# A change to a kernel

A Trainium2 kernel in raw Bass. Each change is traced through the code before it is run; then its result is given, and at the end why.

## The inputs

From the reference program:

~~~python
D_MODEL = 1024
BATCH = 1
SEQ = 512
DEPTH = 1
PLE_DIM = 256
HEAD_DIM = 64
D_CONF = 3 * D_MODEL // 8
D_SHORT = 3 * D_MODEL // 8
D_POOL = D_MODEL - D_CONF - D_SHORT
D_IN = 2 * D_CONF + 3 * D_SHORT + D_POOL
IN_SPLITS = tuple(int(v) for v in np.cumsum([D_CONF, D_CONF, D_SHORT, D_SHORT, D_SHORT]))
CONF_KERNEL = 31
SHORT_KERNEL = 3
POOL_WINDOWS = (2, 4, 8, 16)
N_POOL_GROUPS = len(POOL_WINDOWS)
POOL_GROUP = D_POOL // N_POOL_GROUPS
N_EXPERTS = 32
TOP_K = 4
D_EXPERT = D_MODEL
SWIGLU_LIMIT = 7.0
SWIGLU_ALPHA = 1.702
MOE_BLOCK = 128
LN_EPS = 1e-5
DEEPNORM_ALPHA = float((2 * DEPTH) ** 0.25)
DEEPNORM_BETA = float((8 * DEPTH) ** -0.25)
CTX_LEN = 256
GRID_W = 64
CHUNK = 64
EPS = 1e-6
A_HEADS = 8
A_DK = 128
A_DV = 128
A_CONV = 3
B_HEADS = 8
B_DK = 128
B_DV = 128
P_HEADS = 8
P_NKEYS = 128
P_EXPERTS = P_NKEYS * P_NKEYS
P_TOPK = 16
P_DQ = 128
P_BLOCK = 128
A_QKV = A_HEADS * (2 * A_DK + A_DV)
A_GATE = A_HEADS * A_DV
A_AB = 4 * A_HEADS
def setup_inputs(seed=0):
    out = dict(first_inputs(seed))
    for name, value in second_inputs(seed + 1).items():
        if name != "x":
            out[name + "_2"] = value
    return out
def setup_inputs(seed=0):
    import zlib
    import numpy as np
    out = dict(_drawn_inputs(seed))
    spreads = {}
    factors = {'conv_a_b': 3.426,
     'ln_a_b': 4.742,
     'router_b': 3.22,
     'b_gate_up': 8.0,
     'b_down': 6.585,
     'ln2_b': 2.712,
     'ctx_2': 6.857,
     'c_ctx_2': 8.0,
     'b_ada_2': 4.49,
     'norm1_w_2': 8.0,
     'a_log_2': 3.041,
     'gdn_norm_w_2': 8.0,
     'lb_logits_2': 8.0,
     'hg_norm_w_2': 8.0,
     'norm2_w_2': 8.0,
     'w_query_2': 8.0,
     'sub_keys_2': 8.0,
     'expert_u_2': 8.0,
     'expert_v_2': 8.0,
     'final_norm_w_2': 2.96}
    for name, (base, spread) in spreads.items():
        noise = np.random.default_rng([zlib.crc32(name.encode()), seed]).standard_normal(out[name].shape)
        drawn = base * np.exp(spread * noise) if base else spread * noise
        out[name] = __import__('jax').numpy.asarray(drawn.astype(out[name].dtype))
    for name, factor in factors.items():
        out[name] = (out[name] * factor).astype(out[name].dtype)
    return out
~~~

## The kernel

This version passes the check below. Parts that the changes do not touch are left out, as marked.

~~~python
from contextlib import ExitStack
import concourse.bass as bass
import numpy as np
from concourse import mybir
F32 = mybir.dt.float32
F32R = mybir.dt.float32r
U32 = mybir.dt.uint32
I32 = mybir.dt.int32
ACT = mybir.ActivationFunctionType
ALU = mybir.AluOpType
AX = mybir.AxisListType
P = 128
D = 1024
DC = D // P
# ... lines 15 to 22 left out
        self.eng, self.sem = eng, sem
        self.base, self.i, self.per, self.n = 0, 0, 0, 0
# ... lines 25 to 34 left out
        o.base, o.n = o.base + o.n, 0
# ... lines 36 to 49 left out
        o.base, o.i, o.per, o.n = o.base + n * o.per, 0, 0, 0
def need(eng, sem, value):
    if not isinstance(value, int) or value > 0:
        eng.wait_ge(sem, value)
# ... lines 54 to 60 left out
class Scope:
# ... lines 62 to 70 left out
    def sb(self, name, shape, dt=F32):
        return self.ctx.enter_context(self.nc.sbuf_tensor(f"{self.phase}_{name}", shape, dt))
    def ps(self, name, shape):
        return self.ctx.enter_context(self.nc.psum_tensor(f"{self.phase}_{name}", shape, F32))
    def sem(self, name):
        self.sems.append(self.nc.alloc_semaphore(f"{self.phase}_{name}"))
        return self.sems[-1]
    def block(self):
        return self.ctx.enter_context(self.nc.Block())
class Projection:
# ... lines 81 to 94 left out
    def loads(self, eng, after=None):
# ... lines 96 to 104 left out
    def multiply(self, pe):
        def body(i):
            for n in range(self.SLOTS):
                if self.split:
                    pe.wait_ge(self.low_made, i * self.SLOTS + n + 1)
                else:
                    pe.wait_ge(self.loaded[n], 16 * (i + 1))
                need(pe, self.taken, i * self.SLOTS + n - 1)
                for c in range(self.chunks):
                    for part, (out, x) in enumerate(zip(self.psum[n % 2], self.moving(c))):
                        flags = dict(start=c == 0, stop=c == self.chunks - 1)
                        if self.split:
                            last = split_matmul(pe, out, (self.high[:, n, c], self.low[:, n, c]), x, **flags)
                        else:
                            last = pe.matmul(out, self.slots[:, n, c], x, **flags)
                last.then_inc(self.products, 1)
        rounds(pe, self.tiles // self.SLOTS, body)
# ... lines 122 to 129 left out
    def take(self, eng, copy):
        def body(i):
            for n in range(self.SLOTS):
                eng.wait_ge(self.products, i * self.SLOTS + n + 1)
                copy(i, n, self.psum[n % 2]).then_inc(self.taken, 1)
        rounds(eng, self.tiles // self.SLOTS, body)
class Marks:
    def __init__(self, sem, names):
        self.sem, self.names, self.done, self.waited = sem, names, 0, {}
# ... lines 139 to 143 left out
    def after(self, eng, name, h):
        value = h * len(self.names) + self.names.index(name) + 1
        if h >= 0 and value > self.waited.get(eng.engine, 0):
            self.waited[eng.engine] = value
            eng.wait_ge(self.sem, value)
class Steps:
    def __init__(self, sem, names):
        self.sem, self.names, self.at = sem, names, 0
# ... lines 152 to 156 left out
    def after(self, eng, name, i):
        here = i is ROUND["now"] or isinstance(i, int) and i == ROUND["now"]
        count = self.names.index(name) + 1
        reach = count if here else count - len(self.names)
        if reach <= ROUND["waited"].get(id(self), -10 ** 6) or isinstance(i, int) and i < 0:
            return
        ROUND["waited"][id(self)] = reach
        eng.wait_ge(self.sem, i * len(self.names) + count)
# ... lines 165 to 171 left out
ADA_COLS, ADA_FIRST, ADA_ALL = 512, 4, 12
class Modulation:
    def __init__(self, s, w, blocks, bank, turn, silu_c, mod, b_ada, two, ready):
        self.w, self.blocks, self.bank, self.turn, self.ready = w, blocks, bank, turn, ready
        self.silu_c, self.mod, self.b_ada, self.two = silu_c, mod, b_ada, two
        self.slots = [s.sb(f"ada_w{n}", [P, DC, ADA_COLS]) for n in range(2)]
        self.rows = s.sb("ada_rows", [2, len(blocks), ADA_COLS])
        self.loaded = [s.sem(f"ada_w_loaded{n}") for n in range(2)]
        self.products, self.taken, self.turned, self.added = (s.sem(f"ada_{n}") for n in ("products", "taken", "turned", "added"))
    def load(self, sp, i):
        need(sp, self.products, i - 1)
        sp.dma_start(self.slots[i % 2][:], self.w[self.blocks[i]]).then_inc(self.loaded[i % 2], 16)
    def multiply(self, pe, i):
        pe.wait_ge(self.ready, 1)
        pe.wait_ge(self.loaded[i % 2], 16 * (i // 2 + 1))
        need(pe, self.taken, i)
        for c in range(DC):
            last = pe.matmul(self.bank[0:2, :], self.silu_c[:, c], self.slots[i % 2][:, c], start=c == 0, stop=c == DC - 1)
        last.then_inc(self.products, 1)
    def take(self, act, i):
        act.wait_ge(self.products, i + 1)
        act.activation(self.rows[:, i], self.bank[0:2, :], ACT.Copy).then_inc(self.taken, 1)
    def turn_all(self, pe):
        pe.wait_ge(self.taken, len(self.blocks))
        for i in range(len(self.blocks)):
            for j in range(ADA_COLS // P):
                n = i * ADA_COLS // P + j
                last = pe.transpose(self.turn[:, 2 * n:2 * n + 2], self.rows[:, i, j * P:(j + 1) * P], self.two[0:2, :])
        last.then_inc(self.turned, 1)
    def add(self, v):
        n = len(self.blocks) * ADA_COLS // P
        v.wait_ge(self.turned, 1)
        v.tensor_tensor(self.mod[:], self.turn[:, 0:2 * n].rearrange("p (n q) -> p n q", q=2),
                        self.b_ada[:].unsqueeze(2).to_broadcast([P, n, 2]), ALU.add).then_inc(self.added, 1)
def mixer_phase(nc, d):
    ORDER = (0, 3, 1, 4, 2, 5, 15, 16, 9, 12, 10, 13, 11, 14, 6, 7, 8)
    SLOTS = 4
    with Scope(nc, "mix") as s:
# ... lines 210 to 227 left out
        two, eps = s.sb("two", [P, 2]), s.sb("eps", [P, 1])
        cs = s.sb("cs", [P, 2, DC])
        silu_c = s.sb("silu_c", [P, DC, 2])
        mod = s.sb("mod", [P, ADA_FIRST * 4, 2])
        b_ada = s.sb("b_ada", [P, ADA_FIRST * 4])
# ... lines 233 to 235 left out
        bank = [s.ps(f"bank{n}", [P, SEQ]) for n in range(8)]
# ... lines 237 to 243 left out
        ada = Modulation(s, d["w_ada_2"], range(ADA_FIRST), bank[6], bank[7], silu_c, mod, b_ada, two, silu_made)
# ... lines 245 to 249 left out
        def _(v):
# ... lines 251 to 282 left out
            for g, w in enumerate(WINDOWS):
# ... lines 284 to 289 left out
                scaled = o.mark(v.tensor_scalar(sq[part, m], psums[part, m, dst, body], 1.0 / w, None, ALU.mult))
                tap(2, 17 + 4 * g)
                tap(2, 18 + 4 * g)
                v.wait_ge(dve, scaled)
# ... lines 294 to 337 left out
        def _(sp):
# ... lines 339 to 357 left out
            sp.wait_ge(ada.added, 1)
            sp.dma_start(d["mod"][:, 0:ADA_FIRST * 4], mod[:]).then_inc(mod_stored, 16)
# ... lines 360 to 362 left out
        def _(pool):
# ... lines 364 to 374 left out
            pool.memset(eps[:], LN_EPS).then_inc(zeroed, 1)
            pool.memset(two[:], 0.0).then_inc(zeroed, 1)
# ... lines 377 to 385 left out
            pool.affine_select(out=two[:], in_=two[:], compare_op=ALU.not_equal, fill=1.0, base=0,
                               pattern=[[-1, 2]], channel_multiplier=1).then_inc(zeroed, 1)
# ... lines 388 to 396 left out
        def _(pe):
# ... lines 398 to 423 left out
            def mean_of(c):
                pe.wait_ge(dve, at["added"] + c + 1)
                return pe.matmul(bank[2][:], ones_d[:], z[:, c], start=c == 0, stop=c == DC - 1)
            for n in range(DC):
                pe.wait_ge(out_loaded[n % SLOTS], 16 * (n // SLOTS + 1))
                if n > 1:
                    pe.wait_ge(dve, at["added"] + n - 1)
# ... lines 431 to 447 left out
        def _(act):
# ... lines 449 to 455 left out
            def root(bank, sem):
                act.activation(stat[:, 0], bank, ACT.Ln, bias=eps[:]).then_inc(sem, 1)
                act.wait_ge(sem, 1)
                act.activation(stat[:, 1], stat[:, 0], ACT.Exp, scale=-0.5).then_inc(sem, 1)
            for n in range(IN):
                evict(n)
                if n == 6:
                    act.wait_ge(loads, 16 * SMALL)
                    act.activation(silu_c[:], cs[:].rearrange("p q c -> p c q"), ACT.Silu).then_inc(silu_made, 1)
# ... lines 465 to 491 left out
def route_phase(nc, d):
    with Scope(nc, "route") as s:
# ... lines 494 to 503 left out
        before = s.sb("before", [P, P])
# ... lines 505 to 531 left out
        gbank = [s.ps(f"gate_bank{n}", [P, 512]) for n in range(2)]
        pbank = [s.ps(f"proj_bank{n}", [P, 512]) for n in range(2)]
# ... lines 534 to 617 left out
        def _(sp):
            sp.dma_start(hT[:], d["hT"].rearrange("(c p) t -> p c t", p=P)).then_inc(h_loaded, 16)
            sp.dma_start(rw[:], d["router_w"]).then_inc(r_loaded, 16)
            sp.dma_start(rb[:], d["router_b"].to_broadcast([P, EXPERTS])).then_inc(r_loaded, 16)
# ... lines 622 to 633 left out
        def _(pool):
# ... lines 635 to 637 left out
            pool.iota(lane[:], [[1, EXPERTS]], base=0, channel_multiplier=0,
                      allow_small_or_imprecise_dtypes=True).then_inc(built, 1)
            pool.iota(lo_base[:], [[P, EXPERTS]], base=0, channel_multiplier=0,
                      allow_small_or_imprecise_dtypes=True).then_inc(built, 1)
            pool.iota(blocks[:], [[1, SPILL]], base=0, channel_multiplier=0,
                      allow_small_or_imprecise_dtypes=True).then_inc(built, 1)
            pool.wait_ge(consts, 2)
            pool.affine_select(out=ident[:], in_=ident[:], compare_op=ALU.not_equal, fill=1.0, base=0,
                               pattern=[[-1, P]], channel_multiplier=1).then_inc(consts, 1)
            pool.affine_select(out=before[:], in_=before[:], compare_op=ALU.is_gt, fill=0.0, base=0,
                               pattern=[[1, P]], channel_multiplier=-1).then_inc(consts, 1)
# ... lines 649 to 707 left out
def expert_phase(nc, d):
    UNIT = 2 * D
    with Scope(nc, "moe") as s:
# ... lines 711 to 726 left out
        gu = [[s.ps(f"gate_bank{h}", [P, 512]), s.ps(f"up_bank{h}", [P, 512])] for h in range(HALVES)]
        down = [s.ps(f"down_bank{q}", [P, 512]) for q in range(2)]
        swap = [s.ps(f"swap_bank{q}", [P, 512]) for q in range(2)]
# ... lines 730 to 738 left out
        made, bias_cut = s.sem("consts_made"), s.sem("bias_cut")
# ... lines 740 to 804 left out
        def _(pool):
            pool.memset(ident[:], 0.0).then_inc(made, 1)
            pool.wait_ge(made, 1)
            pool.affine_select(out=ident[:], in_=ident[:], compare_op=ALU.not_equal, fill=1.0, base=0,
                               pattern=[[-1, P]], channel_multiplier=1).then_inc(made, 1)
# ... lines 810 to 905 left out
        def _(act):
# ... lines 907 to 922 left out
            def swished(i, h):
                act.wait_ge(gate_made, 2 * i + (h + 1))
                need(act, act_made, 2 * (i - 1) + (h + 1))
                act.activation(swish[:, h], gate[:, h], ACT.Silu, scale=SWISH).then_inc(swish_made, 1)
# ... lines 927 to 1070 left out
def combine_phase(nc, d):
    with Scope(nc, "combine") as s:
# ... lines 1073 to 1082 left out
        xT = s.sb("xT", [P, DC, SEQ + CTX])
        sq = s.sb("sq", [P, 2, SEQ + CTX])
# ... lines 1085 to 1094 stand in the diff
        sumx, sumc = s.ps("sum_tokens", [P, SEQ]), s.ps("sum_context", [P, CTX])
        small, rest_loaded, ctx_loaded, dest_loaded = (s.sem(n) for n in (
            "small_loaded", "rest_loaded", "context_loaded", "dest_loaded"))
# ... lines 1098 to 1106 stand in the diff
        @block.vector
        def _(v):
            o = Order(v, dve)
            v.wait_ge(small, 64)
            o.link(v.tensor_scalar(scale[:], mod[:, DC:2 * DC], 1.0, None, ALU.add))
# ... lines 1112 to 1133 left out
                                ALU.mult, ALU.add).then_inc(taken, 1)
            v.wait_ge(rooted, 4)
# ... lines 1136 to 1142 stand in the diff
            sp.dma_start(acc[:], d["rest"].rearrange("(t p) c -> p t c", p=P)).then_inc(rest_loaded, 16)
            sp.dma_start(gates[:], d["gates"]).then_inc(small, 16)
            sp.dma_start(ln2[:], d["ln2"]).then_inc(small, 16)
# ... lines 1146 to 1174 stand in the diff
            for t in range(TT):
                for k in range(TOP):
                    pool.indirect_dma_start(out=got[:, t, k], out_offset=None, in_=d["expert_rows"],
# ... lines 1178 to 1186 stand in the diff
                for t in range(TT):
                    last = pe.transpose(bank[c % 2][:, t * P:(t + 1) * P], acc[:, t, c * P:(c + 1) * P], ident[:])
                last.then_inc(swapped, 1)
            for c in range(DC):
# ... lines 1191 to 1210 stand in the diff
                act.activation(sq[:, c % 2], xT[:, c], ACT.Square).then_inc(squared, 1)
            act.wait_ge(swapped, 2 * DC)
            act.activation(root[:, 0:SEQ], sumx[:], ACT.Ln, scale=1.0 / D, bias=eps[:]).then_inc(rooted, 1)
            act.activation(root[:, SEQ:], sumc[:], ACT.Ln, scale=1.0 / D, bias=eps[:]).then_inc(rooted, 1)
            act.wait_ge(rooted, 3)
            act.activation(root[:], root[:], ACT.Exp, scale=-0.5).then_inc(rooted, 1)
            for c in range(DC):
# ... lines 1218 to 1225 stand in the diff
BOTH, ONLY = 5 * HEADS, 6 * HEADS
Z_K, Z_V, Z_FF, Z_FB, Z_I, Z_Q, Z_GA, Z_QB, Z_GB, Z_MA, Z_MB = (HEADS * n for n in range(11))
# ... lines 1228 to 1230 left out
def input_phase(nc, d):
    with Scope(nc, "zin") as s:
# ... lines 1233 to 1238 left out
        bank = [[s.ps(f"tokens{n}", [P, SEQ]), s.ps(f"context{n}", [P, CTX])] for n in range(2)]
        abank = s.ps("ab_bank", [P, TOK // P, AB])
# ... lines 1241 to 1243 left out
        both = Projection(s, "both", d["w_in_2"], 0, BOTH, lambda c: [(hi[:, c, part], lo[:, c, part]) for part in (slice(0, SEQ), slice(SEQ, TOK))],
                          [[b[0][:], b[1][:]] for b in bank], split=True)
        only = Projection(s, "only", d["w_in_2"], BOTH, ONLY, lambda c: [(hi[:, c, 0:SEQ], lo[:, c, 0:SEQ])], [[b[0][:]] for b in bank], split=True)
# ... lines 1247 to 1278 left out
        def _(pe):
# ... lines 1280 to 1286 left out
            both.multiply(pe)
            pe.wait_ge(both.taken, BOTH)
            only.multiply(pe)
# ... lines 1290 to 1309 left out
NB = TOK // P
# ... lines 1311 to 1323 left out
def delta_phase(nc, d):
# ... lines 1325 to 1328 left out
    with Scope(nc, "gdn") as s:
# ... lines 1330 to 1359 left out
        eps = s.sb("eps", [P, 1])
        t_bank, ut_bank = s.ps("t_bank", [P, 4, P]), s.ps("ut_bank", [P, 4, P])
        u_bank = [s.ps(f"u_bank{n}", [P, 4, P]) for n in range(2)]
        out, chain, pre_banks = s.ps("out", [P, SEQ]), s.ps("chain", [P, 4, P]), s.ps("pre_banks", [P, 8, P])
# ... lines 1364 to 1366 left out
        small, made, stored, pre_v, pre_a, pre_t, grow_stored = (s.sem(n) for n in (
            "small_loaded", "made", "stored", "setup_dve", "setup_act", "setup_pe", "grow_stored"))
# ... lines 1369 to 1394 left out
        b3 = lambda a, n=NB: a.unsqueeze(1).to_broadcast([P, n, P])
        c3 = lambda a, n=NB: a.unsqueeze(2).to_broadcast([P, n, P])
# ... lines 1397 to 1400 left out
        def level_mask(r, l, g):
            if g == 1:
                return lv[:, r:r + 2, l].unsqueeze(2).to_broadcast([P, 2, 2, P]).bitcast(U32)
            return lv[:, r + g // 2, l].unsqueeze(1).to_broadcast([P, 4, P]).bitcast(U32)
        head = lambda h: 0 <= h < HEADS
# ... lines 1406 to 1408 left out
        def _(sp):
            for dst, src in ((ab[:], d["ab"]), (alog[:], d["a_log_2"].to_broadcast([P, 2 * HEADS])),
                             (dtb[:], d["dt_bias_2"].to_broadcast([P, 2 * HEADS])), (cw[:], d["conv_w_2"]),
# ... lines 1412 to 1422 left out
            def load_grow(h):
                VP.after(sp, "dif_b", h - 1)
                AM.after(sp, "er_b", h - 1)
                for r in dirs:
                    sp.dma_start(grow[r][:].rearrange("p b t -> p (b t)"),
                                 d["grow"][h + r * HEADS:h + r * HEADS + 1, :].to_broadcast([P, TOK])).then_inc(loaded["grow"], 16)
# ... lines 1429 to 1450 left out
        def _(pool):
# ... lines 1452 to 1458 left out
            pool.affine_select(out=ident[:], in_=ident[:], compare_op=ALU.not_equal, fill=1.0, base=0,
                               pattern=[[-1, P]], channel_multiplier=1).then_inc(made, 1)
            for r, sign in enumerate((1, -1)):
                pool.affine_select(out=seen[r][:], in_=seen[r][:], compare_op=ALU.is_ge, fill=0.0, base=0,
                                   pattern=[[sign, P]], channel_multiplier=-sign).then_inc(made, 1)
                pool.affine_select(out=hide[r][:], in_=hide[r][:], compare_op=ALU.is_gt, fill=BIG, base=0,
                                   pattern=[[-sign, P]], channel_multiplier=sign).then_inc(made, 1)
                pool.affine_select(out=hidet[r][:], in_=hidet[r][:], compare_op=ALU.is_ge, fill=-BIG, base=0,
                                   pattern=[[sign, P]], channel_multiplier=-sign).then_inc(made, 1)
# ... lines 1468 to 1471 left out
            pool.memset(eps[:], RMS_EPS).then_inc(made, 1)
        @block.scalar
        def _(act):
# ... lines 1475 to 1488 left out
            def silu(h, n):
# ... lines 1490 to 1495 left out
                AP.mark(f"s{n}", h, act.activation(z[:], c[:], ACT.Silu))
# ... lines 1497 to 1500 left out
            def root_k(h):
                TP.after(act, "sumk", h)
                AP.mark("lnk", h, act.activation(rk[:], pre_flat[:, 0:WIDE], ACT.Ln, bias=eps[:]))
                AP.after(act, "lnk", h)
                AP.mark("rk", h, act.activation(rk[:], rk[:], ACT.Exp, scale=-0.5))
            def root_q(h):
                TP.after(act, "sumq", h)
                AP.mark("lnq", h, act.activation(rq[:], pre_flat[:, 0:SEQ], ACT.Ln, bias=eps[:]))
                AP.after(act, "lnq", h)
                AP.mark("rq", h, act.activation(rq[:], rq[:], ACT.Exp, scale=-0.5))
            def take(name, h, dst, n=NB):
                TP.after(act, {"ktok": "tk", "vtok": "tv", "mt_f": "tm_f", "mt_b": "tm_b"}.get(name, name), h)
                if name == "kk":
                    VP.after(act, "kkb_b", h - 1)
                elif name == "kq":
                    VM.after(act, "pt_b", h - 1)
                elif name == "vtok":
                    VM.after(act, "vb_b", h - 1)
                elif name == "ktok":
                    VM.after(act, "kd_b", h - 2)
                else:
                    TL.after(act, f"t{LAST}_2", h - 2)
                    VP.after(act, f"xta_{name[-1]}", h - 2)
                AP.mark(name, h, act.activation(dst, pre_banks[:, 0:n], ACT.Copy))
# ... lines 1525 to 1547 left out
            def gates(h):
                act.wait_ge(loaded["g"], 16 * (h + 1))
                VE.after(act, "o2", h - 1)
                AS.mark("gate", h, act.activation(gate[:], zg[:], ACT.Silu))
# ... lines 1552 to 1555 left out
            def root_out(h):
                TE.after(act, "sumsq", h)
                AE.mark("lno", h, act.activation(ro[:], pre_flat[:, 0:SEQ], ACT.Ln, bias=eps[:], scale=1.0 / P))
                AE.after(act, "lno", h)
                AE.mark("ro", h, act.activation(ro[:], ro[:], ACT.Exp, scale=-0.5))
            for p in PERIODS:
                n, lev, ahead = p + 1, head(p), head(p + 1)
                for l in LV:
# ... lines 1564 to 1574 left out
                    if l == 5 and ahead:
                        take("kq", n, kq[:], NBX)
# ... lines 1577 to 1585 left out
                    if l == 4 and ahead:
                        take("ktok", n, ktok[n % 2][:])
                    if l == 5 and ahead:
                        take("vtok", n, vtok[:])
                    if l == 6 and ahead:
                        take("mt_f", n, mt[n % 2][:, half(0)])
# ... lines 1592 to 1599 left out
                    if l == 4 and ahead:
                        take("kk", n, kk[:])
                        decay(n, 0)
                    if l == 6 and ahead:
                        take("mt_b", n, mt[n % 2][:, half(1)])
# ... lines 1605 to 1782 left out
        def _(ve):
            s_ = Order(ve, pre_v)
            ve.wait_ge(small, 96)
            s_.link(ve.tensor_tensor(sp1[:], ab[:, :, 0:2 * HEADS], dtb[:].unsqueeze(1).to_broadcast([P, NB, 2 * HEADS]), ALU.add))
# ... lines 1787 to 1791 left out
            s_.link(ve.tensor_tensor(sp1[:], sp1[:], alog[:].unsqueeze(1).to_broadcast([P, NB, 2 * HEADS]), ALU.mult))
# ... lines 1793 to 2004 left out
def scan_phase(nc, d):
# ... lines 2006 to 2012 left out
    with Scope(nc, "gla") as s:
# ... lines 2014 to 2028 left out
        lbl = s.sb("lb_logits", [P, 2, HEADS])
        lb, oml, lbm1 = (s.sb(n, [P, HEADS]) for n in ("lb", "oml", "lbm1"))
# ... lines 2031 to 2040 stand in the diff
        VG = Marks(s.sem("dve_gates"), ["k_f", "k_b"] + [f"{n}_{r}" for r in R for n in ("bc", "dm", "dl")])
        VS = Marks(s.sem("dve_scan"), [f"{n}_{r}" for r in R for n in ("kd", "ke", "qe")]
                   + [n for r in R for n in [f"pt_{r}", f"qd_{r}"] + steps(r)])
        VE = Marks(s.sem("dve_end"), ["o1", "o2"])
        AG = Marks(s.sem("act_gates"), ["sg_f", "sg_b", "q", "lf_f", "lf_b", "v0", "v1"])
# ... lines 2046 to 2055 left out
        head = lambda h: 0 <= h < HEADS
        PERIODS = range(-1, HEADS + 2)
        @block.sync
        def _(sp):
            sp.dma_start(lbl[:], d["lb_logits_2"]).then_inc(small, 16)
            sp.dma_start(nw[:], d["hg_norm_w_2"]).then_inc(small, 16)
            def load_f(h):
                for r in dirs:
                    AG.after(sp, f"sg_{R[r]}", h - 1)
                    sp.dma_start(fz[r][:], d["zT"][h + (Z_FF, Z_FB)[r]]).then_inc(loaded[f"f{r}"], 16)
            def load_qi(h):
                AG.after(sp, "q", h - 1)
                sp.dma_start(qz[:], d["zT"][h + Z_QB, :, 0:SEQ]).then_inc(loaded["q"], 16)
                TG.after(sp, "tv1", h - 1)
                sp.dma_start(iz[:], d["zT"][h + Z_I]).then_inc(loaded["i"], 16)
# ... lines 2071 to 2079 stand in the diff
                    sp.dma_start(d["obT"][p - 2], o2[:]).then_inc(stored, 16)
# ... lines 2081 to 2088 stand in the diff
            pool.memset(ident[:], 0.0).then_inc(made, 1)
            pool.memset(ones[:], 1.0 / P).then_inc(made, 1)
# ... lines 2091 to 2093 left out
            pool.memset(eps[:], RMS_EPS).then_inc(made, 1)
            pool.wait_ge(made, 6)
            pool.affine_select(out=ident[:], in_=ident[:], compare_op=ALU.not_equal, fill=1.0, base=0,
                               pattern=[[-1, P]], channel_multiplier=1).then_inc(made, 1)
            pool.memset(keep[:].rearrange("p (c n) -> p c n", n=CHUNK)[:, :, 0:1], 0.0).then_inc(made, 1)
            for r, sign in enumerate((1, -1)):
                pool.affine_select(out=mask[r][:], in_=mask[r][:], compare_op=ALU.is_ge, fill=0.0, base=0,
                                   pattern=[[sign, P]], channel_multiplier=-sign).then_inc(made, 1)
# ... lines 2102 to 2109 left out
            pool.wait_ge(gates_cleared, 16 * PEER_KEYS // 4)
        @block.scalar
# ... lines 2112 to 2117 stand in the diff
                    act.wait_ge(loaded[f"f{r}"], 16 * (h + 1))
                    VG.after(act, f"k_{R[r]}", h - 1)
                    AG.after(act, f"lf_{R[r]}", h - 1)
                    AG.mark(f"sg_{R[r]}", h, act.activation(sg[r][:], fz[r][:], ACT.Sigmoid))
                act.wait_ge(loaded["q"], 16 * (h + 1))
                VS.after(act, "qd_b", h - 2)
                AG.mark("q", h, act.activation(q[h % 2][:], qz[:], ACT.Silu))
            def values(h):
                TO.after(act, "out", h - 2)
                for n, (a, b) in enumerate(spans):
                    TG.after(act, f"tv{n}", h)
                    AG.mark(f"v{n}", h, act.activation(v[h % 2][:, a:b], tr[n][:, 0:b - a], ACT.Copy))
            def logs(h):
                act.wait_ge(lbs, 3)
                for r in dirs:
                    VG.after(act, f"bc_{R[r]}", h - 1)
                    AG.after(act, f"sg_{R[r]}", h)
                    AG.mark(f"lf_{R[r]}", h, act.activation(lf[r][:], sg[r][:], ACT.Ln, scale=oml[:, h:h + 1], bias=lb[:, h:h + 1]))
# ... lines 2136 to 2156 left out
            def keys(h, r):
                for n, (a, b) in enumerate(spans):
                    TS.after(act, f"tk{n}_{R[r]}", h)
                    TS.after(act, f"kv1_{R[r]}", h - 1)
                    AS.mark(f"kdt{n}_{R[r]}", h, act.activation(kdt[r][:, a:b], tr[n][:, 0:b - a], ACT.Copy))
# ... lines 2162 to 2167 left out
            def gates(h):
                act.wait_ge(loaded["g"], 16 * (h + 1))
                VE.after(act, "o2", h - 1)
                AN.mark("gate", h, act.activation(gate[:], gz[:], ACT.Silu))
            def log_out(h):
                TO.after(act, "sumsq", h)
                VE.after(act, "o1", h - 1)
                AN.mark("lno", h, act.activation(inv[:], ssb[:], ACT.Ln, scale=DK_SCALE ** 2, bias=eps[:]))
# ... lines 2176 to 2197 left out
        def _(pe):
            pe.wait_ge(made, 12)
            pe.wait_ge(lbs, 7)
            def turn_keys(h, r):
                VS.after(pe, f"kd_{R[r]}", h)
                for n, (a, b) in enumerate(spans):
                    if r:
                        AS.after(pe, f"kdt{n}_f", h)
                    else:
                        AG.after(pe, f"v{n}", h)
                    for c in range(a, b):
                        last = pe.transpose(tr[n][:, c - a], kd[r][:, c * P:(c + 1) * P], ident[:])
                    TS.mark(f"tk{n}_{R[r]}", h, last)
            def turn_values(h):
                pe.wait_ge(loaded["i"], 16 * (h + 1))
                for n, (a, b) in enumerate(spans):
                    AS.after(pe, f"kdt{n}_b", h - 1)
                    for c in range(a, b):
                        last = pe.transpose(tr[n][:, c - a], iz[:, c * P:(c + 1) * P], ident[:])
# ... lines 2217 to 2229 left out
            def updates(h, r):
                x = R[r]
                AS.after(pe, f"kdt1_{x}", h)
                AG.after(pe, "v1", h)
# ... lines 2234 to 2255 left out
                TO.mark("out", h, last)
            def sums(h):
# ... lines 2258 to 2263 stand in the diff
                    scores(p, 0)
                    updates(p, 0)
                    turn_keys(p, 1)
                    scores(p, 1)
                if head(p + 1):
# ... lines 2269 to 2275 stand in the diff
            ve.wait_ge(small, 32)
            ve.tensor_tensor(lb[:], lbl[:, 0], lbl[:, 1], ALU.subtract).then_inc(lbs, 1)
# ... lines 2278 to 2286 left out
            def lengths(h):
                for r in dirs:
                    AG.after(ve, f"sg_{R[r]}", h)
                    VS.after(ve, f"kd_{R[r]}", h - 1)
                    VG.mark(f"k_{R[r]}", h, ve.tensor_scalar(k[r][:], sg[r][:], lbm1[:, h:h + 1], oml[:, h:h + 1], ALU.mult, ALU.add))
            def sums_of_logs(h, r):
                x = R[r]
                order = (lambda a: a[:]) if r == 0 else (lambda a: a[:, ::-1])
                AG.after(ve, f"lf_{x}", h)
# ... lines 2296 to 2300 left out
                VG.mark(f"dm_{x}", h, ve.tensor_tensor(by_chunk(dm[r][:]), b[:, 0:NX],
                                                       b[:, 0:NX, mid[r]:mid[r] + 1].to_broadcast([P, NX, CHUNK]), ALU.subtract))
                VG.mark(f"dl_{x}", h, ve.tensor_tensor(by_chunk(dl[r][:]), b[:, :, end[r]:end[r] + 1].to_broadcast([P, NCH, CHUNK]),
                                                       b, ALU.subtract))
            def decayed(h, r):
# ... lines 2306 to 2314 left out
                AG.after(ve, "q", h)
                VS.mark(f"qe_{x}", h, ve.tensor_tensor(qe[r][:], q[h % 2][:], e1[r][:], ALU.mult))
            def visible(h, r):
# ... lines 2318 to 2320 left out
                VS.mark(f"pt_{x}", h, ve.copy_predicated(pt[r][:], mask[r][:].unsqueeze(1).to_broadcast([P, 4, P]).bitcast(U32), ptb[:]))
# ... lines 2322 to 2346 left out
            for p in PERIODS:
# ... lines 2348 to 2360 left out
                    sums_of_logs(p + 1, 0)
                if head(p):
# ... lines 2363 to 2368 stand in the diff
    with Scope(nc, "merge") as s:
        mh, ml = (s.sb(n, [P, DC, SEQ], F32R) for n in ("oa_high", "oa_low"))
# ... lines 2371 to 2373 left out
        part = s.sb("part", [P, 2, SEQ])
        sq = s.sb("sq", [P, 2, SEQ])
        root = s.sb("root", [P, SEQ])
        mod, w2, scale = s.sb("mod", [P, 6 * DC, 2]), s.sb("w2", [P, DC]), s.sb("scale", [P, DC])
        ones, ident, eps = s.sb("ones", [P, P]), s.sb("ident", [P, P]), s.sb("eps", [P, 1])
        oa, ob, t = x3, x2, mg[:, 0:DC]
        bank = [s.ps(f"bank{n}", [P, SEQ]) for n in range(4)]
        turn = [s.ps(f"turn{n}", [P, SEQ]) for n in range(2)]
        total = s.ps("total", [P, SEQ])
# ... lines 2383 to 2385 left out
        names = ("x2_loaded", "small_loaded", "made", "sigs", "w_high", "w_low", "products", "taken", "oa_high", "oa_low", "ob_high", "ob_low",
                 "merged", "merged_high", "merged_low", "scale_made", "squared", "summed", "rooted", "scaled", "t_made", "t_high", "t_low",
                 "turned", "tok_made", "stored")
        (x2_l, small, made, sigs, w_high, w_low, products, taken, oa_high, oa_low, ob_high, ob_low, merged, merged_high, merged_low,
         scale_made, squared, summed, rooted, scaled, t_made, t_high, t_low, turned, tok_made, stored) = (s.sem(n) for n in names)
        block = s.block()
        @block.vector
        def _(v):
# ... lines 2394 to 2404 left out
            v.tensor_scalar(scale[:], mod[:, SC2:SC2 + DC, 0], 1.0, None, ALU.add).then_inc(scale_made, 1)
# ... lines 2406 to 2425 left out
            for n in range(DC):
                k = 2 * DC + n
                v.wait_ge(products, k + 1)
                v.scalar_tensor_tensor(x3[:, n], bank[k % 4][:], mod[:, G1 + n, 0:1], x2[:, n], ALU.mult, ALU.add).then_inc(taken, 1)
# ... lines 2430 to 2434 left out
            for c in range(DC):
                v.scalar_tensor_tensor(t[:, c], x3[:, c], scale[:, c:c + 1], root[:], ALU.mult, ALU.mult).then_inc(scaled, 1)
# ... lines 2437 to 2443 left out
        def _(sp):
            def load(k):
                need(sp, w_low, k - SLOTS + 1)
                w = d[("w_pa_2", "w_pb_2", "w_o_2")[k // DC]][k % DC]
                sp.dma_start(raw[:, k % SLOTS], w.rearrange("p c e -> p (c e)")).then_inc(w_l[k % SLOTS], 16)
            load(0)
            for n in range(4):
                sp.dma_start(oa[:, 2 * n:2 * n + 2], d["oaT"][2 * n:2 * n + 2].rearrange("h p t -> p h t")).then_inc(oa_l[n], 16)
            load(1)
            sp.dma_start(mg[:, 0:DC], d["zT"][Z_MA:Z_MA + DC, :, 0:SEQ].rearrange("h p t -> p h t")).then_inc(mg_l[0], 16)
            load(2)
            load(3)
            sp.dma_start(mod[:], d["mod"]).then_inc(small, 16)
            sp.dma_start(w2[:], d["norm2_w_2"]).then_inc(small, 16)
            sp.dma_start(ob[:], d["obT"].rearrange("h p t -> p h t")).then_inc(ob_l, 16)
            load(4)
            sp.dma_start(mg[:, DC:2 * DC], d["zT"][Z_MB:Z_MB + DC, :, 0:SEQ].rearrange("h p t -> p h t")).then_inc(mg_l[1], 16)
            for k in range(5, 12):
                load(k)
            sp.wait_ge(ob_low, DC)
            sp.dma_start(x2[:], d["x2T"]).then_inc(x2_l, 16)
            for k in range(12, TILES):
                load(k)
# ... lines 2467 to 2470 left out
        def _(pool):
            pool.memset(ones[:], 1.0).then_inc(made, 1)
            pool.memset(eps[:], RMS_EPS).then_inc(made, 1)
            pool.memset(ident[:], 0.0).then_inc(made, 1)
            pool.wait_ge(made, 3)
            pool.affine_select(out=ident[:], in_=ident[:], compare_op=ALU.not_equal, fill=1.0, base=0,
                               pattern=[[-1, P]], channel_multiplier=1).then_inc(made, 1)
# ... lines 2478 to 2504 left out
        def _(act):
# ... lines 2506 to 2544 left out
            act.activation(root[:], total[:], ACT.Ln, scale=1.0 / D, bias=eps[:]).then_inc(rooted, 1)
            act.wait_ge(rooted, 1)
            act.activation(root[:], root[:], ACT.Exp, scale=-0.5).then_inc(rooted, 1)
            for c in range(DC):
                act.wait_ge(scaled, c + 1)
                act.activation(t[:, c], t[:, c], ACT.Identity, bias=mod[:, SH2 + c, 0:1]).then_inc(t_made, 1)
# ... lines 2551 to 2559 left out
def peer_phase(nc, d, th, tl, tok):
# ... lines 2561 to 2564 left out
    with Scope(nc, "peer") as s:
# ... lines 2566 to 2581 left out
        tick, eps = s.sb("tick", [P, 1]), s.sb("eps", [P, 1])
# ... lines 2583 to 2588 left out
        mod, wf = s.sb("mod", [P, 6 * DC, 2]), s.sb("wf", [P, DC])
# ... lines 2590 to 2604 left out
        bank = [s.ps(f"bank{n}", [P, SEQ]) for n in range(8)]
# ... lines 2606 to 2631 left out
        head = lambda h: slice(h * TOPK, (h + 1) * TOPK)
# ... lines 2633 to 2637 left out
        def _(v):
# ... lines 2639 to 2648 left out
            for h in range(HEADS):
# ... lines 2650 to 2669 left out
                for t in range(TT):
                    V.mark(f"cand{t}", h, v.tensor_tensor(cand[:, t].rearrange("p (a b) -> p a b", b=TOPK),
                                                          top[:, t, 0].unsqueeze(2).to_broadcast([P, TOPK, TOPK]),
                                                          top[:, t, 1].unsqueeze(1).to_broadcast([P, TOPK, TOPK]), ALU.add))
# ... lines 2674 to 2697 left out
                for c, key in enumerate((key1, key2)):
                    V.after(v, "topf", h)
                    wide = [P, TT * TOPK, TOPK]
                    V.mark(f"is{c}", h, v.tensor_tensor(is_at[:, c], posf[:, c].rearrange("p t k -> p (t k)").unsqueeze(2).to_broadcast(wide),
                                                        ramp[:].unsqueeze(1).to_broadcast(wide), ALU.is_equal))
                    V.after(v, f"is{c}", h)
                    four = is_at[:, c].rearrange("p (t k) a -> p t k a", t=TT)
                    V.mark(f"at{c}", h, v.tensor_tensor(four, four, topf[:, :, c].unsqueeze(2).to_broadcast([P, TT, TOPK, TOPK]), ALU.mult))
# ... lines 2706 to 2713 left out
                V.mark("cell", h, v.scalar_tensor_tensor(cell[:, :, head(h)], pair[:, 0:TD, head(h)], float(DENSE),
                                                         token[:, 0:TD].unsqueeze(2).to_broadcast([P, TD, TOPK]), ALU.mult, ALU.add))
                V.mark("expert", h, v.tensor_copy(expert[:, head(h)], pair[:, TD, head(h)]))
                V.mark("gates", h, v.tensor_tensor(gate[:, :, head(h)], eg[:], esum[:].unsqueeze(2).to_broadcast([P, TT, TOPK]), ALU.mult))
                low(h * PER + 12)
                if h:
# ... lines 2720 to 2722 left out
                    for t in range(TD):
                        D2.mark(f"same{t}", h - 1, v.tensor_tensor(same, pair[:, t, 0:h * TOPK].unsqueeze(1).to_broadcast(past),
                                                                   pair[:, t, head(h)].unsqueeze(2).to_broadcast(past), ALU.is_equal))
                        D2.after(v, f"same{t}", h - 1)
                        D2.mark(f"their{t}", h - 1, v.tensor_tensor(same, same, gate[:, t, 0:h * TOPK].unsqueeze(1).to_broadcast(past), ALU.mult))
# ... lines 2728 to 2798 left out
            for c in range(DC):
                o.mark(v.scalar_tensor_tensor(x3[:, c], bank[c][:], mod[:, G2 + c, 0:1], x3[:, c], ALU.mult, ALU.add))
# ... lines 2801 to 2805 left out
        def _(sp):
# ... lines 2807 to 2810 left out
            def load(k):
                need(sp, cut_low, k - 3)
                sp.dma_start(raw[:, k % 4], source(k)).then_inc(unit_l[k % 4], 16)
# ... lines 2814 to 2822 left out
            for k in range(LAST):
# ... lines 2824 to 2827 left out
                load(k)
# ... lines 2829 to 2834 left out
                if k == VBASE + 8:
                    V.after(sp, "gates", HEADS - 1)
                    sp.dma_start(x3, d["x3T"]).then_inc(x_l, 16)
                    sp.dma_start(mod[:], d["mod"]).then_inc(small, 16)
# ... lines 2839 to 2844 left out
        def _(pool):
            pool.memset(ident[:], 0.0).then_inc(made, 1)
            pool.iota(ramp[:], [[1, TOPK]], base=0, channel_multiplier=0, allow_small_or_imprecise_dtypes=True).then_inc(made, 1)
            pool.iota(token[:], [[P, TT]], base=0, channel_multiplier=1, allow_small_or_imprecise_dtypes=True).then_inc(made, 1)
            pool.memset(tick[:], 0.0).then_inc(made, 1)
            pool.memset(ones[:], 1.0).then_inc(made, 1)
            pool.memset(eps[:], RMS_EPS).then_inc(made, 1)
            pool.wait_ge(made, 6)
            pool.affine_select(out=ident[:], in_=ident[:], compare_op=ALU.not_equal, fill=1.0, base=0,
                               pattern=[[-1, P]], channel_multiplier=1).then_inc(made, 1)
            cells = d["gate_matrix"].rearrange("m e t -> (m e t)").unsqueeze(1)
# ... lines 2856 to 2925 left out
        def _(act):
# ... lines 2927 to 2930 left out
            def take(k):
                act.wait_ge(products, k + 1)
                if is_query(k):
                    T.after(act, "scores", k // PER - 1)
                    act.activation(qs[:, k % PER], bank[k % 4][:], ACT.Copy).then_inc(taken, 1)
                else:
                    m = u_tile(k)
                    need(act, hid_stored[m % 2], 16 * (m // 2))
                    act.activation(gel[:, m % 2], bank[k % 4][:, 0:DENSE], ACT.Gelu).then_inc(taken, 1)
# ... lines 2940 to 2981 left out
            act.activation(root, bank[0][:], ACT.Ln, scale=1.0 / D, bias=eps[:]).then_inc(rooted, 1)
# ... lines 2983 to 3056 left out
~~~

## The check

Each version is built for the chip and then run in the instruction-level simulator with its race detector on. The run must end, and the outputs must be finite and agree with the reference within bounds. A version can fail by a data race, a semaphore race, a deadlock, NaN or inf, wrong values, a read of memory that it has not written, or a refusal by the build. The simulator fills memory that was never written with NaN and refuses most reads of bytes that still belong to an earlier tile.

## Change 1, to the kernel above

~~~diff
--- before.py
+++ after.py
@@ -1085,10 +1085,7 @@
         hT = s.sb("hT", [P, DC, SEQ + CTX])
         root = s.sb("root", [P, SEQ + CTX])
         mod = s.sb("mod", [P, 2 * DC, 2])
-        late = s.sb("late_mod", [P, 4 * DC, 2])
-        b_ada = s.sb("b_ada", [P, 4 * DC])
-        cs, silu_c = s.sb("cs", [P, 2, DC]), s.sb("silu_c", [P, DC, 2])
-        two, eps = s.sb("two", [P, 2]), s.sb("eps", [P, 1])
+        eps = s.sb("eps", [P, 1])
         w1 = s.sb("w1", [P, DC])
         scale = s.sb("scale", [P, DC, 2])
         bank = [s.ps(f"bank{n}", [P, 512]) for n in range(2)]
@@ -1098,9 +1095,7 @@
         gathered = [s.sem(f"rows_gathered{t}") for t in range(TT)]
         made, dve, rooted, swapped, taken, squared, stored = (s.sem(n) for n in (
             "made", "dve_steps", "rooted", "swapped", "taken", "squared", "stored"))
-        late_loaded, silu_made, scaled, shifted, late_stored = (s.sem(n) for n in ("late_loaded", "silu_made", "scaled", "shifted", "late_stored"))
-        ada = Modulation(s, d["w_ada_2"], range(ADA_FIRST, ADA_ALL), s.ps("ada_bank", [P, ADA_COLS]), s.ps("ada_turn", [P, 8 * DC]),
-                         silu_c, late, b_ada, two, silu_made)
+        scaled, shifted = s.sem("scaled"), s.sem("shifted")
         block = s.block()
         at = {}
         parts = ((slice(0, SEQ), 0), (slice(SEQ, SEQ + CTX), 1))
@@ -1136,7 +1131,6 @@
             for c in range(DC):
                 for part, q in parts:
                     v.scalar_tensor_tensor(hT[:, c, part], xT[:, c, part], scale[:, c, q:q + 1], root[:, part], ALU.mult, ALU.mult).then_inc(scaled, 1)
-            ada.add(v)
         @block.sync
         def _(sp):
             sp.dma_start(dest[:], d["dest"]).then_inc(dest_loaded, 16)
@@ -1146,29 +1140,18 @@
             sp.dma_start(mod[:], d["mod"][:, 0:2 * DC]).then_inc(small, 16)
             sp.dma_start(w1[:], d["norm1_w_2"]).then_inc(small, 16)
             sp.dma_start(xT[:, :, SEQ:], d["ctxT"].rearrange("(c p) t -> p c t", p=P)).then_inc(ctx_loaded, 16)
-            sp.dma_start(cs[:, 0], d["c_2"]).then_inc(late_loaded, 16)
-            sp.dma_start(cs[:, 1], d["c_ctx_2"]).then_inc(late_loaded, 16)
-            sp.dma_start(b_ada[:], d["b_ada_2"][:, 2 * DC:]).then_inc(late_loaded, 16)
-            for i in range(ADA_ALL - ADA_FIRST):
-                ada.load(sp, i)
             sp.wait_ge(taken, DC)
             sp.dma_start(d["x2T"], xT[:, :, 0:SEQ]).then_inc(stored, 16)
             for c in range(DC):
                 sp.wait_ge(shifted, 2 * c + 2)
                 sp.dma_start(d["h2T"][:, c], hT[:, c]).then_inc(stored, 16)
-            sp.wait_ge(ada.added, 1)
-            sp.dma_start(d["mod"][:, 2 * DC:], late[:]).then_inc(late_stored, 16)
-            sp.wait_ge(late_stored, 16)
             sp.wait_ge(stored, 16 * (DC + 1))
         @block.gpsimd
         def _(pool):
             pool.memset(ident[:], 0.0).then_inc(made, 1)
             pool.memset(ones[:], 1.0).then_inc(made, 1)
-            pool.memset(two[:], 0.0).then_inc(made, 1)
             pool.memset(eps[:], RMS_EPS).then_inc(made, 1)
-            pool.wait_ge(made, 4)
-            pool.affine_select(out=two[:], in_=two[:], compare_op=ALU.not_equal, fill=1.0, base=0,
-                               pattern=[[-1, 2]], channel_multiplier=1).then_inc(made, 1)
+            pool.wait_ge(made, 3)
             pool.affine_select(out=ident[:], in_=ident[:], compare_op=ALU.not_equal, fill=1.0, base=0,
                                pattern=[[-1, P]], channel_multiplier=1).then_inc(made, 1)
             pool.wait_ge(dest_loaded, 16)
@@ -1178,9 +1161,7 @@
                                             in_offset=bass.IndirectOffsetOnAxis(ap=dest[:, t, k:k + 1], axis=0)).then_inc(gathered[t], 16)
         @block.tensor
         def _(pe):
-            for i in range(5):
-                ada.multiply(pe, i)
-            pe.wait_ge(made, 6)
+            pe.wait_ge(made, 4)
             pe.wait_ge(dve, at["normed"])
             for c in range(DC):
                 need(pe, taken, c - 1)
@@ -1191,20 +1172,12 @@
                 pe.wait_ge(squared, c + 1)
                 pe.matmul(sumx[:], ones[:], sq[:, c % 2, 0:SEQ], start=c == 0, stop=c == DC - 1)
                 pe.matmul(sumc[:], ones[:], sq[:, c % 2, SEQ:], start=c == 0, stop=c == DC - 1).then_inc(swapped, 1)
-            for i in range(5, ADA_ALL - ADA_FIRST):
-                ada.multiply(pe, i)
-            ada.turn_all(pe)
         @block.scalar
         def _(act):
-            act.wait_ge(late_loaded, 48)
-            act.activation(silu_c[:], cs[:].rearrange("p q c -> p c q"), ACT.Silu).then_inc(silu_made, 1)
-            for i in range(4):
-                ada.take(act, i)
             act.wait_ge(dve, at["var"])
             act.activation(rstd[:], rstd[:], ACT.Sqrt).then_inc(rooted, 1)
-            ada.take(act, 4)
             act.wait_ge(ctx_loaded, 16)
-            act.wait_ge(made, 6)
+            act.wait_ge(made, 4)
             for c in range(DC):
                 act.wait_ge(taken, c + 1)
                 need(act, swapped, DC + c - 1 if c > 1 else 0)
@@ -1218,8 +1191,6 @@
                 for part, q in parts:
                     act.wait_ge(scaled, 2 * c + q + 1)
                     act.activation(hT[:, c, part], hT[:, c, part], ACT.Identity, bias=mod[:, c, q:q + 1]).then_inc(shifted, 1)
-                if c % 3 == 1:
-                    ada.take(act, 5 + c // 3)
 HEADS = 8
 GRID_W = 64
 TOK = SEQ + CTX
@@ -2031,10 +2002,18 @@
         nw, eps = s.sb("nw", [P, 1]), s.sb("eps", [P, 1])
         ident, ones = s.sb("ident", [P, P]), s.sb("ones", [P, P])
         zeros = s.sb("zeros", [P, 4, DENSE])
+        cs, silu_c = s.sb("cs", [P, 2, DC]), s.sb("silu_c", [P, DC, 2])
+        late, b_ada = s.sb("late_mod", [P, 4 * DC, 2]), s.sb("b_ada", [P, 4 * DC])
+        w_ada = [s.sb(f"w_ada{n}", [P, DC, ADA_COLS]) for n in range(2)]
+        w_ada_loaded = [s.sem(f"w_ada_loaded{n}") for n in range(2)]
+        late_loaded, silu_made, ada_products, late_made, late_stored = (s.sem(n) for n in (
+            "late_loaded", "silu_made", "ada_products", "late_made", "late_stored"))
         gates_cleared = s.sem("gates_cleared")
         tr = [s.ps(f"transposes{n}", [P, 4, P]) for n in range(2)]
         kvb = [s.ps(f"kv{n}", [P, 4, P]) for n in range(3)]
         ptb, ob, ssb = s.ps("scores", [P, 4, P]), s.ps("out", [P, SEQ]), s.ps("sumsq", [P, SEQ])
+        ada_sums = tr[1][:, 2:4].rearrange("p a t -> p (a t)")[:, 0:8 * DC].rearrange("p (n q) -> p n q", q=2)
+        LATE = ADA_ALL - ADA_FIRST
         loaded = {n: s.sem(f"{n}_loaded") for n in ("f0", "f1", "i", "q", "g")}
         small, made, stored, lbs = s.sem("small_loaded"), s.sem("made"), s.sem("stored"), s.sem("bounds")
         steps = lambda x: [f"s{c}_{x}" for c in range(NCH - 1)]
@@ -2071,9 +2050,16 @@
             def load_gate(h):
                 AN.after(sp, "gate", h - 1)
                 sp.dma_start(gz[:], d["zT"][h + Z_GB, :, 0:SEQ]).then_inc(loaded["g"], 16)
+            def load_ada(i):
+                need(sp, ada_products, i - 1)
+                sp.dma_start(w_ada[i % 2][:], d["w_ada_2"][ADA_FIRST + i]).then_inc(w_ada_loaded[i % 2], 16)
             load_f(0)
             load_qi(0)
             load_gate(0)
+            sp.dma_start(cs[:, 0], d["c_2"]).then_inc(late_loaded, 16)
+            sp.dma_start(cs[:, 1], d["c_ctx_2"]).then_inc(late_loaded, 16)
+            sp.dma_start(b_ada[:], d["b_ada_2"][:, 2 * DC:]).then_inc(late_loaded, 16)
+            load_ada(0)
             for p in PERIODS:
                 if head(p - 2):
                     VE.after(sp, "o2", p - 2)
@@ -2081,8 +2067,13 @@
                 if head(p + 2):
                     load_f(p + 2)
                     load_qi(p + 2)
+                if 0 < p + 1 < LATE:
+                    load_ada(p + 1)
                 if head(p) and p:
                     load_gate(p)
+            sp.wait_ge(late_made, 1)
+            sp.dma_start(d["mod"][:, 2 * DC:], late[:]).then_inc(late_stored, 16)
+            sp.wait_ge(late_stored, 16)
             sp.wait_ge(stored, 16 * HEADS)
         @block.gpsimd
         def _(pool):
@@ -2112,6 +2103,8 @@
         def _(act):
             act.wait_ge(lbs, 1)
             act.activation(lb[:], lb[:], ACT.Sigmoid).then_inc(lbs, 1)
+            act.wait_ge(late_loaded, 48)
+            act.activation(silu_c[:], cs[:].rearrange("p q c -> p c q"), ACT.Silu).then_inc(silu_made, 1)
             act.wait_ge(made, 12)
             def sigmoids(h):
                 for r in dirs:
@@ -2258,6 +2251,17 @@
                 AO.after(pe, "sq", h)
                 AN.after(pe, "lno", h - 1)
                 TO.mark("sumsq", h, pe.matmul(ssb[:], ones[:], sq[:], start=True, stop=True))
+            def modulate(i, part):
+                if head(i + 1):
+                    AG.after(pe, "v1", i + 1)
+                pe.wait_ge(silu_made, 1)
+                pe.wait_ge(w_ada_loaded[i % 2], 16 * (i // 2 + 1))
+                for j in (2 * part, 2 * part + 1):
+                    for c in range(DC):
+                        last = pe.matmul(ada_sums[:, i * ADA_COLS // P + j], w_ada[i % 2][:, c, j * P:(j + 1) * P], silu_c[:, c],
+                                         start=c == 0, stop=c == DC - 1)
+                if part:
+                    last.then_inc(ada_products, 1)
             for p in PERIODS:
                 if head(p):
                     turn_keys(p, 0)
@@ -2269,7 +2273,9 @@
                     turn_values(p + 1)
                 if head(p):
                     updates(p, 1)
+                    modulate(p, 0)
                     outputs(p)
+                    modulate(p, 1)
                     sums(p)
         @block.vector
         def _(ve):
@@ -2363,6 +2369,9 @@
                     states(p, 1)
                 if head(p + 1):
                     sums_of_logs(p + 1, 1)
+            ve.wait_ge(late_loaded, 48)
+            ve.wait_ge(ada_products, LATE)
+            ve.tensor_tensor(late[:], ada_sums, b_ada[:].unsqueeze(2).to_broadcast([P, 4 * DC, 2]), ALU.add).then_inc(late_made, 1)
 G1, SH2, SC2, G2 = 2 * DC, 3 * DC, 4 * DC, 5 * DC
 def merge_phase(nc, d, th, tl, tok):
     TILES, SLOTS = 3 * DC, 4
~~~

### Trace

1. Hunks in order.
 - Combine, tiles: `late`, `b_ada`, `cs`, `silu_c`, `two` go; `eps` stays.
 - Combine, semaphores: the `Modulation` object with its two PSUM banks goes; `scaled`, `shifted` stay.
 - Combine, engines: loads, multiplies, takes, turn, add and the store to `d["mod"]` go; `made` counts fall from 4/6 to 3/4.
 - Scan, tiles: `cs`, `silu_c`, `late`, `b_ada`, two `w_ada` slots, semaphores, and `ada_sums`, a view of `tr[1][:, 2:4]`.
 - Scan, sync: `load_ada(i)`, three small loads, the late store.
 - Scan, scalar: one Silu into `silu_c`.
 - Scan, tensor: `modulate(i, part)` around `outputs(p)`.
 - Scan, vector: one add into `late` at the end.

2. Combine, `made`. The Pool memsets `ident`, `ones`, `eps` give 3; `pool.wait_ge(made, 3)` matches; the remaining `affine_select` gives 4. PE and ACT both wait for 4. `small` still receives gates, ln2, mod and w1, four times 16, so `v.wait_ge(small, 64)` can be met. Some vector lines are left out; no printed line asks for 5 or 6.

3. Combine, removed waits. Could a removed block have carried a wait that others needed? ACT's `late_loaded` and `ada.take` waits guarded only removed tiles. ACT's read of `mod` as bias comes after `scaled`, which the vector engine raises after `small` 64. The first PE transposes keep `made` 4 and `at["normed"]`. Nothing else rested on the removed waits.

4. Who writes `d["mod"][:, 2 * DC:]` before its readers? Combine loads only `0:2 * DC`, written in mix (`ADA_FIRST * 4` = 16 = 2·8). The merge and peer phases load all of `d["mod"]`; merge consumes `obT`, which scan stores. Scan's sync stream ends with `sp.wait_ge(late_stored, 16)`, so the store has landed before that stream ends.

5. Arithmetic. The old path took `silu_c.T @ w` as [2,512] rows and turned each 128 columns into [128,2]. The new one takes the stationary operand `w_ada[i % 2][:, c, j*P:(j+1)*P]` [128,128] and moving `silu_c[:, c]` [128,2], which gives [128,2] directly. For i=0, j=0..3 the columns are n=0..3; for i=7 they are 28..31. The old `n = i*4 + j` agrees. `ada_sums` has 8·8=64 floats, viewed as [32,2], matching `late` [P,32,2]. Output goes to PSUM in fp32, N=2, within one bank.

6. Accumulation bits. As the Trainium skill on PSUM states, a start clears written bits over the whole 2 KiB bank and written quadrants, but not data. Each j runs c=0..7 back to back on PE, with no other matmul between, so no foreign start falls inside a group. Later starts from other j, or transposes into `tr[1]`, clear bits of finished sums only, and their data stays. The last read takes data, not bits. Do the transposes overwrite columns 2:4 of `tr[1]`? They write `tr[n][:, c - a]`; the `spans` line is left out. TOK//P is 6 and the bank holds 4 blocks; a 4+2 split leaves 2:4 free. The line itself is not visible.

7. Bank sharing, PE write against ACT read in `tr[1]`. PE in period p runs `turn_keys(p,0)`, `updates(p,0)`, `turn_keys(p,1)`, `turn_values(p+1)`, `updates(p,1)`, `modulate(p,0)`, `outputs(p)`, `modulate(p,1)`. ACT reads the bank in `keys` and `values`.
 - p=0: `modulate(0,0)` waits `AG.after(pe, "v1", 1)`, value 1·7+7=14. `turn_values(1)` had already waited for `kdt1_b` of 0. So both reads are finished.
 - p=3: the same with v1 of 4, value 35.
 - p=7: `head(8)` is false, so there is no AG wait. `turn_values` was not called either, and `updates(7,1)` waits `AS.after(pe, "kdt1_b", 7)`, the last ACT read.
 The next ACT read, `kdt1_f` of p+1, waits on `tk1_f`, marked on a PE transpose issued after `modulate(p,1)`. Matmuls complete in program order according to the skill on TensorE, so this read is behind the writes.

8. Deadlock by the earlier wait for v1. Formerly v1 of p+1 was first needed in `turn_keys(p+1,0)`; now it is needed before `outputs(p)`. What does ACT need for `values(p+1)`? `TO.after(act, "out", p - 1)`, already past; `tv` of p+1, issued by PE before this wait. The AG names place lf_f, lf_b before v0: `logs(p+1)` needs `bc` of p and `sg` of p+1, neither from `outputs(p)`. The order in which ACT calls `values(p+1)` against the square of `out` p is in lines left out; if the square came first, PE and ACT would block. Printed dependencies contain no cycle.

9. Weight slots. `load_ada(i)` waits for products i−1, meaning that blocks 0..i−2 are done; slot i%2 was last used by i−2. `load_ada(0)` and `load_ada(1)` need nothing. `load_ada(1)` issues at SP period 0, `load_ada(4)` at period 3 with wait 3, `load_ada(7)` at period 6 with wait 6; `0 < p + 1 < LATE` stops at 7. PE waits 16·(i//2+1): 16 for 0 and 1, 64 for 6 and 7. A slot's second DMA starts only after its first was consumed, so no two in-flight DMAs share a semaphore.

10. Does `load_ada` stall SP ahead of `load_gate(p)`? At period p it waits for `modulate(p-1,1)`. `load_qi(p+2)` just before it already waits for `tv1` of p+1, which PE issues later than that. At p=6, with `head(8)` false, PE reaches `modulate(5,1)` without gate 6. The load for `modulate(p)` is issued in SP period p−1, behind waits PE has already passed. No cycle.

11. Small operands. The three loads give `late_loaded` 48, waited in full by ACT before Silu and by the vector engine before the add. They are issued after `load_gate(0)`, which has no effective wait at head 0. PE waits `silu_made` 1.

12. Final add. The vector engine waits for products 8, the end of `modulate(7,1)`. PE afterwards writes `ssb`, a different bank, and ACT has no read of `tr[1]` left. One PSUM input, one SBUF input, SBUF output: legal. `late_made` then releases the store.

13. Space. PSUM remains 2+3+3=8 banks, since `ada_sums` is a view. SBUF grows by 2·8·512·4=32768 bytes plus 512; the phase total cannot be formed because tile lines are left out.

14. Weighing. No printed line shows a fault. The riskiest access is the modulation matmul beside ACT's copies out of `tr[1]`; `AG.after(pe, "v1", i + 1)` closes it, and for the last head `AS.after(pe, f"kdt1_{x}", h)` does. The remainder rests on `spans`, ACT's call order and SBUF room, all unprinted. The forecast is a pass.

Verdict before the run: it passes the check (chance of passing: 83 in 100).

### Result

The version passed the check. It also gave the right result on a Trainium2 chip.

## Why change 1 passed

A near version failed with a data race:

~~~text
PsumBankConflict: PSUM bank conflict (core 0): PE WRITE(gla_transposes1) and the earlier Activation READ(gla_transposes1) both use PSUM bank 1, partitions 0-31, and nothing orders them: the earlier instruction is Activation instruction #1296 and engine PE is only synchronized with Activation instructions through #1289.
Prior Instruction I-11395 : ACT Activation wait:S[gla_pe_gates]>=4 out=[dt.float32@gla_v1_set+512:[[768, 128], [1, 256]]] in=[dt.float32@gla_transposes1_set:[[512, 128], [1, 256]], 0, 1, 0] func=ActivationFunctionType.Copy  update:S[gla_act_gates]++1
[cut]
~~~

From that version to this one:

~~~diff
--- before.py
+++ after.py
@@ -2253,4 +2253,6 @@
                 TO.mark("sumsq", h, pe.matmul(ssb[:], ones[:], sq[:], start=True, stop=True))
             def modulate(i, part):
+                if head(i + 1):
+                    AG.after(pe, "v1", i + 1)
                 pe.wait_ge(silu_made, 1)
                 pe.wait_ge(w_ada_loaded[i % 2], 16 * (i // 2 + 1))
~~~

The easiest place to break is `tr[1]`. `ada_sums` is a view of its last two blocks, while ACT copies transposed values out of the first two. By the Trainium skill on PSUM, TensorE and ScalarE may not use one bank and quadrant at once, even at disjoint columns.

In period p, PE issues `turn_values(p + 1)`, which writes `tr[1]`, then `updates(p, 1)`, then `modulate(p, 0)`. The printed waits of `updates` are only for `kdt1_b` and `v1` of head p. So `AG.after(pe, "v1", i + 1)` alone places the modulation write behind ACT's `v1` copy of head p+1.

The near version differs only by lacking that wait and its `if head(i + 1):`. Its message names the ACT copy of 256 columns from `gla_transposes1` into `gla_v1`, waiting for `gla_pe_gates` 4: the second transposed part of head 1. That copy is #1296, but PE was synchronized only through #1289. The message gives bank 1, partitions 0-31. PE's write is named only by tensor; it is likely the first matmul of `modulate(0, 0)`. With the line, PE waits for 1·7+7 = 14 on the `AG` semaphore.

At p=7 there is no head 8, and `updates(7, 1)` has already waited for the last ACT read, `kdt1_b`.

The trace in hindsight. The forecast was right. Step 7 decided it: it set ACT's copies against PE's writes in one bank and closed them with the line that the near version lacks; its 14 and 35 recount correctly. Only step 4 slips in a detail: the sync stream ends with `sp.wait_ge(stored, 16 * HEADS)`, one line after the `late_stored` wait, and its conclusion stands. 

Step 6 rested on the unprinted `spans`; the message shows the `v1` copy reading 256 columns, so blocks 2:4 are free of it. Step 8 rested on ACT's unprinted call order and step 13 on unprinted tiles; the passing run settles both, with no deadlock and room for the 33280 added bytes. Step 2's left-out vector lines are settled too. Of the steps' facts, the chip run confirms only the final result.

To carry over. When new matmuls borrow free columns of a PSUM bank that another engine still copies from, check that a wait on the latest copy out of that bank, not only on the columns written, stands before the first new write, the last head included.
